# A change to a kernel

A Trainium2 kernel in raw Bass. Each change is traced through the code before it is run; then its result is given, and at the end why.

## The inputs

From the reference program:

~~~python
D_MODEL = 1024
BATCH = 1
SEQ = 512
DEPTH = 2
N_MIXERS = 3
POOL_WINDOWS = (2, 4, 8, 16)
POOL_GROUPS = len(POOL_WINDOWS)
POOL_GROUP_DIM = D_MODEL // POOL_GROUPS
SGU_CHUNK = 128
SGU_WIDTH = D_MODEL
SGU_HEAD_DIM = 128
SGU_HEADS = SGU_WIDTH // SGU_HEAD_DIM
MLA_HEADS = 16
MLA_Q_LORA = 256
MLA_KV_LORA = 128
MLA_NOPE = 128
MLA_ROPE = 64
MLA_V = 128
ROPE_THETA = 10000.0
Q_BLOCK = 128
D_FF = 4 * D_MODEL
RMS_EPS = 1e-6
LN_EPS = 1e-5
MAX_POS_OFFSET = 4096
N_POOL_LAYERS = len(range(0, DEPTH, N_MIXERS))
N_SGU_LAYERS = len(range(1, DEPTH, N_MIXERS))
N_MLA_LAYERS = len(range(2, DEPTH, N_MIXERS))
DEPTH_2 = 1
HEAD_DIM = 64
D_ATTN = D_MODEL // 2
D_RWKV = D_MODEL - D_ATTN
N_Q_HEADS = D_ATTN // HEAD_DIM
N_KV_HEADS = max(1, N_Q_HEADS // 4)
Q_PER_KV = N_Q_HEADS // N_KV_HEADS
D_KV = N_KV_HEADS * HEAD_DIM
WINDOW = 128
BLOCK = 128
N_BUCKETS = 32
MAX_DISTANCE = 128
N_RWKV_HEADS = D_RWKV // HEAD_DIM
LORA_DECAY = 64
LORA_ICLR = 64
LORA_GATE = 128
def setup_inputs(seed=0):
    out = dict(first_inputs(seed))
    for name, value in second_inputs(seed + 1).items():
        if name != "x":
            out[name + "_2"] = value
    return out
def setup_inputs(seed=0):
    import zlib
    import numpy as np
    out = dict(_drawn_inputs(seed))
    spreads = {}
    factors = {'sgu_ln_g': 2.818,
     'sgu_ln_b': 8.0,
     'norm_mix_post_2': 3.461,
     'norm_ffn_pre_2': 3.413,
     'norm_ffn_post_2': 4.987,
     'sinks_2': 8.0,
     'ln_x_g_2': 4.145,
     'ln_x_b_2': 4.465,
     'conv_b_2': 3.446}
    for name, (base, spread) in spreads.items():
        noise = np.random.default_rng([zlib.crc32(name.encode()), seed]).standard_normal(out[name].shape)
        drawn = base * np.exp(spread * noise) if base else spread * noise
        out[name] = __import__('jax').numpy.asarray(drawn.astype(out[name].dtype))
    for name, factor in factors.items():
        out[name] = (out[name] * factor).astype(out[name].dtype)
    return out
~~~

## The kernel

This version passes the check below. Parts that the changes do not touch are left out, as marked.

~~~python
import math
from contextlib import ExitStack
import numpy as np
import concourse.bass as bass
from concourse import mybir
F32 = mybir.dt.float32
FR = mybir.dt.float32r
ACT = mybir.ActivationFunctionType
ALU = mybir.AluOpType
AX = mybir.AxisListType.X
P = 128
D = 1024
DT = D // P
T = 512
DFF = 4096
POOL_WINDOWS = (2, 4, 8, 16)
RMS_EPS = 1e-6
# ... lines 18 to 26 left out
VEC_AT = {}
_at = 0
for _name, _rows in VECS:
    VEC_AT[_name] = _at
# ... lines 31 to 40 left out
def constants():
    r = np.arange(P)
    row, col = r[:, None], r[None, :]
# ... lines 44 to 70 left out
SLABS = {"mlp0": 0, "sgu_in": 32, "sgu_out": 40, "mlp1": 44, "proj": 76, "w_out": 86, "ffn": 90}
N_SLABS = 138
GROUPS = {"mlp0": 0, "sgu_in": 12, "sgu_out": 16, "mlp1": 18, "proj": 30, "w_out": 35, "ffn": 37}
PROJ_TILES = ((18, 19, 10, 11), (12, 13, 4, 5), (0, 1, 2, 3), (6, 7, 8, 9), (14, 15, 16, 17))
UNITS = 8
LOOKED_AHEAD = 1
def emptied_by():
# ... lines 78 to 84 stand in the diff
        table.append([])
        for e in tiles:
# ... lines 87 to 101 left out
WIDE = wide_uses()
WIDE_AT = {use: x for x, use in enumerate(WIDE)}
WIDE_EMPTIER = {"values": "act", "scores": "dve", "pair_b": "dve", "pair_k": "dve", "rows": "act", "probs": "act",
                "gate": "act", "bonus": "dve", "attn": "act"}
WIDE_EMPTIED = [(WIDE_EMPTIER[name], sum(WIDE_EMPTIER[n] == WIDE_EMPTIER[name] for n, _ in WIDE[:x + 1]))
                for x, (name, _) in enumerate(WIDE)]
ADA_RING = 4
# ... lines 109 to 119 stand in the diff
    "act": ("silu_made", "table_made", "bs_copied", "v_rooted", "second_rooted", "scale_copied", "first_copied", "decay_copied", "rates_copied", "keys_squared",
            "key_norms_rooted", "o_squared", "o_rooted"),
# ... lines 122 to 136 left out
class Tally:
    def __init__(self, sem):
        self.sem, self.n = sem, 0
    def on(self, ins):
        ins.then_inc(self.sem, 1)
        self.n += 1
        return self.n
class Places:
    def __init__(self, nc):
        def keep(name, shape, dt=F32):
            return nc.alloc_sbuf_tensor(name, shape, dt)
        self.xT = keep("xT", [P, DT, T])
# ... lines 149 to 152 left out
        self.gain = keep("gain", [P, 48])
        self.rstd_diag = keep("rstd_diag", [P, 4, P])
        self.rstd_rows = keep("rstd_rows", [P, 4])
        self.scale_rows = keep("scale_rows", [P, 2, 4])
        self.tmp = keep("tmp", [P, 2, T])
        self.sink = keep("sink", [P, 8])
        self.c_act = keep("c_act", [P, DT])
# ... lines 160 to 165 stand in the diff
            def place(name, shape, dt=F32):
                return stack.enter_context(nc.sbuf_tensor(name, shape, dt, side=side) if side
                                           else nc.sbuf_tensor(name, shape, dt))
            return stack, place
        def rings(n):
            stack, place = stage(self)
# ... lines 172 to 175 left out
        s, place = stage(self)
# ... lines 177 to 187 left out
        early, place = stage(self)
        self.h_hi = place("h_hi", [P, DT, T], FR)
        self.h_lo = place("h_lo", [P, DT, T], FR)
        s, place = stage(self)
# ... lines 192 to 197 left out
        s, place = stage(self)
# ... lines 199 to 210 left out
        s, place = stage(self)
# ... lines 212 to 215 left out
        s, place = stage(self)
        self.lora = place("lora", [P, T])
        self.scale = place("scale", [P, T])
        s.close()
        mixer, place = stage(self, "right")
        self.ar = place("ar", [P, 4, 2, T])
        self.kkT = place("kkT", [P, 4, T])
        self.vvT = place("vvT", [P, 4, T])
        self.bT = place("bT", [P, 4, T])
        self.gT = place("gT", [P, 4, T])
        self.bonus = place("bonus", [P, 4, T])
# ... lines 227 to 233 left out
        s, place_s = stage(self, "right")
# ... lines 235 to 239 left out
        self.bias = place_brief("bias", [P, 8, 256])
# ... lines 241 to 243 left out
        late, place = stage(self)
        self.attnT = place("attnT", [P, 4, T])
        self.o_rows = place("o_rows", [P, 4, 8, 64])
        s, place_s = stage(self)
# ... lines 248 to 270 left out
        m_parts, place = stage(self)
        self.m_hi = place("m_hi", [P, DT, T], FR)
        self.m_lo = place("m_lo", [P, DT, T], FR)
        s, place_s = stage(self)
        self.o_sq = place_s("o_sq", [P, 4, 8, 64])
        self.gs = place_s("gs", [P, 2, 4, 8])
# ... lines 277 to 283 stand in the diff
        late.close()
        mixer.close()
        ring = rings(2)
        s, place = stage(self)
        self.f_hi = place("f_hi", [P, DT, T], FR)
# ... lines 289 to 305 stand in the diff
        return hi[:, s % 2], lo[:, s % 2]
# ... lines 307 to 311 left out
    def col(self, name, k):
        return self.vec[:, VEC_AT[name] + k:VEC_AT[name] + k + 1]
    def modv(self, layer, part, k):
        a = 54 * layer + 8 * part + k
        return self.mod[:, a:a + 1]
# ... lines 317 to 324 stand in the diff
    if norm in ADDED_ON_POOL:
        return "pool_added", 7 * ADDED_ON_POOL.index(norm) + k
    return "dve_added", sum(additions(n) for n in ADDED_ON_DVE[:ADDED_ON_DVE.index(norm)]) + k
def slab_sources(t):
    def block(w, k, cols):
        return w[512 * k:512 * k + 512, cols].rearrange("(k p) n -> p k n", p=P)
    def linear(w, kslabs, groups, k0=0):
# ... lines 332 to 336 left out
    def ffn():
        up, down = t["w_ffn_up_2"], t["w_ffn_down_2"]
        out = []
        for half in range(2):
# ... lines 341 to 377 left out
def sync_program(sy, t, out, m, sem):
    sy.dma_start(m.const[:, 0:P], t["const"][:, 0:P]).then_inc(sem("ident_in"), 16)
    sy.dma_start(m.vec_rows[:, :, :], t["vecs"].rearrange("(j p) n -> p j n", p=P)).then_inc(sem("vec_in"), 16)
# ... lines 381 to 390 left out
    for s, parts in enumerate(slab_sources(t)):
# ... lines 392 to 396 left out
        if len(parts) == 1:
            (cols, src), = parts
            for k in (0, 2):
                sy.dma_start(m.raw[:, s % 2, k:k + 2, cols], src[:, k:k + 2]).then_inc(sem(f"raw_in{s % 2}"), 16)
        else:
            for cols, src in parts:
                sy.dma_start(m.raw[:, s % 2, :, cols], src).then_inc(sem(f"raw_in{s % 2}"), 16)
        if s == SLABS["w_out"]:
# ... lines 405 to 415 stand in the diff
        engine, count = EMPTIED[group][n]
        te.wait_ge(sem(f"{engine}_emptied"), count)
    def slab(s, group, hi, lo, first, last, before_k=None, before_n=None, weights_stationary=True, k_outer=False, after_n=None):
# ... lines 419 to 441 left out
    def norm_mean(norm, squares):
        name, count = added(norm, additions(norm))
        te.wait_ge(sem(name), count)
        apart = norm in LAST_APART
        for j in range(4):
            mm = te.matmul(bank[:, 4, j:j + 1], squares[:, 3, P * j:P * j + P], m.mean_ones[:, 0:1], start=j == 0, stop=not apart,
                           skip_group_check=True)
        if apart:
            te.wait_ge(sem("squared"), 8 * norm + 8)
# ... lines 451 to 463 stand in the diff
        te.matmul(m.rstd_bank, ones[:, :], m.rstd_diag[:, :, :].rearrange("p j t -> p (j t)"),
                  start=True, stop=True).then_inc(sem("spread"), 1)
    def normed(norm, k):
        te.wait_ge(sem("normed_hi"), 8 * NORMED[norm] + k + 1)
        te.wait_ge(sem("normed_lo"), 8 * NORMED[norm] + k + 1)
# ... lines 469 to 471 left out
        mm = te.transpose(bank[:, 7, P * j:P * j + P], m.vec_rows[:, j], ident)
# ... lines 473 to 524 left out
                te.wait_ge(sem("x_mixed"), 2 * g - 1 + n)
# ... lines 526 to 538 left out
    def mlp(layer, norm, next_norm, u_hi, u_lo, sq, beside=None):
        s0, g0 = SLABS[f"mlp{layer}"], GROUPS[f"mlp{layer}"]
        norm_spread(norm)
        for half in range(2):
            for g in range(4):
                group, s = g0 + 6 * half + g, s0 + 16 * half + 2 * g
                for k in range(2):
                    def before_n(n):
# ... lines 547 to 549 left out
                            te.wait_ge(sem("x_mixed"), 8)
                    def before_k(kk):
# ... lines 552 to 554 left out
            for g in range(2):
                group, s = g0 + 6 * half + 4 + g, s0 + 16 * half + 8 + 4 * g
                for k in range(4):
                    def before_n(n):
                        emptied(group - 1, n)
                    def before_k(kk):
# ... lines 561 to 585 left out
    def two_slabs(name, g, hi, lo, before_k=None, weights_stationary=True, k_outer=False, beside=None):
        group, s = GROUPS[name] + g, SLABS[name] + 2 * g
        for k in range(2):
            def before_n(n):
# ... lines 590 to 681 left out
    def blocks(part):
# ... lines 683 to 686 left out
        for j in (2 * part, 2 * part + 1):
            tok = slice(P * j, P * j + P)
# ... lines 689 to 695 left out
    for place in range(5):
        group, s = GROUPS["proj"] + place, SLABS["proj"] + 2 * place
        for k in range(2):
            def before_n(n):
                emptied(group - 1, n)
            def before_k(kk):
# ... lines 702 to 723 left out
        n, half = divmod(it, 2)
# ... lines 725 to 731 left out
        mm.then_inc(sem("wide_full"), 1)
# ... lines 733 to 738 left out
        mm.then_inc(sem("wide_full"), 1)
    def values(it):
        n, half = divmod(it, 2)
        te.wait_ge(sem("wide_emptied_act"), WIDE_EMPTIED[WIDE_AT["probs", it]][1])
# ... lines 743 to 754 left out
        mm.then_inc(sem("wide_full"), 1)
    def pair(name, u, stationary):
        j, i0, slot = m.block(u)
        tok = slice(P * j, P * j + P)
# ... lines 759 to 762 left out
        mm.then_inc(sem("wide_full"), 1)
    def rows(u):
        j, i0, slot = m.block(u)
        tok = slice(P * j, P * j + P)
        b = wide("rows", u)
        te.wait_ge(sem("kend_made"), u + 1)
# ... lines 769 to 773 left out
        mm.then_inc(sem("wide_full"), 1)
    def key_values(u):
        slot = m.block(u)[2]
        te.wait_ge(sem("wide_emptied_dve"), WIDE_EMPTIED[WIDE_AT["pair_k", u]][1])
        te.wait_ge(sem("wide_emptied_act"), WIDE_EMPTIED[WIDE_AT["rows", u]][1])
# ... lines 779 to 789 left out
            te.wait_ge(sem("pt_made"), u)
# ... lines 791 to 852 left out
        te.wait_ge(sem("pt_made"), u + 1)
        before = 2 * u if c else 2 * (u - 2) + 1
# ... lines 855 to 874 left out
        mm.then_inc(sem("wide_full"), 1)
# ... lines 876 to 880 left out
        mm.then_inc(sem("wide_full"), 1)
# ... lines 882 to 885 left out
        mm.then_inc(sem("wide_full"), 1)
# ... lines 887 to 896 left out
    for u in range(UNITS):
# ... lines 898 to 920 left out
        step(u, 0)
# ... lines 922 to 927 stand in the diff
            mm = te.transpose(bank[:, 4 + i, P * j:P * j + P], m.o_rows[:, j].rearrange("p h d -> p (h d)")[:, P * i:P * i + P], ident)
# ... lines 929 to 932 left out
    for g in range(2):
        group, s = GROUPS["w_out"] + g, SLABS["w_out"] + 2 * g
        for k in range(2):
            def before_n(n):
# ... lines 937 to 953 stand in the diff
            group, s = g0 + 10 * half + i, s0 + 24 * half + 2 * i
            for k in range(2):
# ... lines 956 to 962 stand in the diff
            group, s = g0 + 10 * half + 8 + g, s0 + 24 * half + 16 + 4 * g
            for k in range(4):
                def before_n(n):
                    emptied(group - 1, n)
                def before_k(kk):
# ... lines 968 to 983 stand in the diff
    def split_to(until):
# ... lines 985 to 991 left out
    def emptied(group, n):
        engine, count = EMPTIED[group][n]
        se.wait_ge(sem(f"{engine}_emptied"), count)
    def full(last_slab, group, n):
        if n < 3:
            se.wait_ge(sem("tile_full"), 3 * group + n + 1)
# ... lines 998 to 1006 stand in the diff
        place = squares[:, (k - 1) % 3] if k else squares[:, 3]
        se.activation(place, src, ACT.Square).then_inc(sem("squared"), 1)
    def root(norm):
        se.wait_ge(sem("meaned"), norm + 1)
        se.activation(m.rstd_rows[:, :], bank[:, 4, 0:4], ACT.Sqrt, bias=m.eps[:, 0:1]).then_inc(sem("rooted"), 1)
    def normalise_hi(norm, hi, shift=None):
        for k in range(DT):
            se.wait_ge(sem("scaled"), 8 * NORMED[norm] + k + 1)
            if shift:
                ins = se.activation(hi[:, k], m.tmp[:, k % 2], ACT.Identity, bias=shift(k))
            else:
                ins = se.activation(hi[:, k], m.tmp[:, k % 2], ACT.Copy)
            ins.then_inc(sem("normed_hi"), 1)
# ... lines 1020 to 1042 left out
        se.activation(m.h[:, k, 16:], m.tmp[:, k % 2], ACT.Identity, bias=m.modv(0, 0, k)).then_inc(sem("h_made"), 1)
# ... lines 1044 to 1046 left out
    se.wait_ge(sem("x_mixed"), 8)
# ... lines 1048 to 1052 left out
        for half in range(2):
# ... lines 1054 to 1062 left out
                    se.activation(m.tmp[:, n % 2], bank[:, n], ACT.Relu).then_inc(sem("act_emptied"), 1)
# ... lines 1064 to 1092 left out
        place = m.tmp[:, (o - 1) % 2] if o else m.first_rstd
# ... lines 1094 to 1106 left out
        s, group = SLABS["sgu_in"] + 2 * g, GROUPS["sgu_in"] + g
# ... lines 1108 to 1120 left out
            se.activation(place, bank[:, n], ACT.Gelu).then_inc(sem("act_emptied"), 1)
# ... lines 1122 to 1176 left out
        s, group = SLABS["proj"] + 2 * place, GROUPS["proj"] + place
# ... lines 1178 to 1185 left out
                se.activation(dest[o], bank[:, n], ACT.Copy, scale=0.125 if o < 4 else 1.0).then_inc(sem("act_emptied"), 1)
# ... lines 1187 to 1202 left out
    se.wait_ge(sem("spread"), NORM_FINAL + 1)
# ... lines 1204 to 1222 left out
    def wide_full(name, u):
        x = WIDE_AT[name, u]
        se.wait_ge(sem("wide_full"), x + 1)
        return 2 * (x % 2)
    def exps(it, heads):
        n, half = divmod(it, 2)
# ... lines 1229 to 1231 left out
        for i in heads:
            ins = se.activation(m.scores[:, i, j0:], m.scores[:, i, j0:], ACT.Exp, bias=sm[:, 1, i:i + 1],
                                accum_out=sm[:, 3, i:i + 1])
# ... lines 1235 to 1241 left out
        se.activation(m.p_t[:, j0:].rearrange("p q i t -> p q (i t)"), bank[:, b + j0:b + 2], ACT.Copy).then_inc(sem("wide_emptied_act"), 1)
# ... lines 1243 to 1250 left out
                      flat[:, 768:1024].rearrange("p (i h d) -> p i h d", i=2, h=2), ACT.Copy).then_inc(sem("wide_emptied_act"), 1)
# ... lines 1252 to 1255 left out
    def out_copy(u):
# ... lines 1257 to 1259 left out
        to = m.o_rows[:, j, 2 * i0:2 * i0 + 4].rearrange("p (i h) d -> p h i d", h=2)
# ... lines 1261 to 1272 left out
    se.activation(m.v_rows[:, :, :], bank[:, b].rearrange("p (n d) -> p n d", n=4), ACT.Copy).then_inc(sem("wide_emptied_act"), 1)
# ... lines 1274 to 1276 left out
    for u in range(UNITS):
# ... lines 1278 to 1291 left out
        else:
            for part in range(2):
                b = wide_full("gate", part)
                se.activation(m.gT[:, 2 * part:2 * part + 2], bank[:, b:b + 2], ACT.Copy).then_inc(sem("wide_emptied_act"), 1)
        if u % 2:
            n = u // 2
# ... lines 1298 to 1333 stand in the diff
        for i in range(8):
            s, group = s0 + 2 * i, g0 + i
            split_to(s + 2)
            for n in range(4):
# ... lines 1338 to 1341 left out
                se.activation(m.conv[:, n], bank[:, n], ACT.Identity, scale=m.col("conv_w_2", 128 + place),
                              bias=m.col("conv_b_2", place)).then_inc(sem("conv_started"), 1)
            split_to(s + 3)
            for n in range(2):
                tile = 16 * half + 2 * i + n
                emptied(group, n)
                se.activation(m.conv[:, n], m.conv[:, n], ACT.Gelu_apprx_tanh).then_inc(sem("gate_made"), 1)
                se.wait_ge(sem("f_made"), tile + 1)
                se.activation(m.u3_hi[:, 2 * i + n], m.conv[:, n], ACT.Copy).then_inc(sem("f_hi_made"), 1)
        for g in range(2):
            s, group = s0 + 16 + 4 * g, g0 + 8 + g
            for k in range(4):
# ... lines 1354 to 1369 stand in the diff
def vector_program(ve, t, m, sem):
    bank, ident = m.bank, m.ident
    own = Tally(sem("dve_step"))
# ... lines 1373 to 1385 left out
    def emptied(group, n):
        engine, count = EMPTIED[group][n]
        ve.wait_ge(sem(f"{engine}_emptied"), count)
    def inverse_and_diagonal(norm):
        ve.wait_ge(sem("rooted"), norm + 1)
        n = own.on(ve.reciprocal(m.rstd_rows[:, :], m.rstd_rows[:, :]))
        ve.wait_ge(own.sem, n)
        ve.tensor_tensor(m.rstd_diag[:, :, :], ident.unsqueeze(1).broadcast_to([P, 4, P]),
                         m.rstd_rows[:, :].unsqueeze(2).broadcast_to([P, 4, P]), ALU.mult).then_inc(sem("diag_made"), 1)
    def add_square(norm, k, squares):
        before = 8 * norm + k + 1
        ve.wait_ge(sem("squared"), before)
        if k > 1:
            name, count = added(norm, k - 1)
            ve.wait_ge(sem(name), count)
        ve.tensor_tensor(squares[:, 3], squares[:, 3], squares[:, (k - 1) % 3], ALU.add).then_inc(sem("dve_added"), 1)
    def normalise_lo(norm, src, lo, hi, gain, shift=None):
        at = 8 * NORMED[norm]
        ve.wait_ge(sem("spread"), norm + 1)
        def scale(k):
            if k >= 2:
                ve.wait_ge(sem("normed_hi"), at + k - 1)
                ve.wait_ge(sem("normed_lo"), at + k - 1)
            ve.scalar_tensor_tensor(out=m.tmp[:, k % 2], in0=src[:, k], scalar=gain(k), in1=m.rstd_bank,
                                    op0=ALU.mult, op1=ALU.mult).then_inc(sem("scaled"), 1)
        scale(0)
        for k in range(DT):
            if k + 1 < DT:
                scale(k + 1)
            ve.wait_ge(sem("scaled"), at + k + 1)
            ve.wait_ge(sem("normed_hi"), at + k + 1)
            if shift:
                ins = ve.scalar_tensor_tensor(out=lo[:, k], in0=m.tmp[:, k % 2], scalar=shift(k), in1=hi[:, k].bitcast(F32),
                                              op0=ALU.add, op1=ALU.subtract)
            else:
                ins = ve.tensor_tensor(lo[:, k], m.tmp[:, k % 2], hi[:, k].bitcast(F32), ALU.subtract)
            ins.then_inc(sem("normed_lo"), 1)
# ... lines 1423 to 1447 left out
        return ve.scalar_tensor_tensor(out=m.gain[:, at:at + 8], in0=m.mod[:, scale_at:scale_at + 8], scalar=1.0,
                                       in1=m.vec[:, norm_at:norm_at + 8], op0=ALU.add, op1=ALU.mult)
# ... lines 1450 to 1462 left out
    ve.wait_ge(sem("spread"), 1)
    for k in range(DT):
        if k >= 2:
            ve.wait_ge(sem("h_made"), k - 1)
        ve.scalar_tensor_tensor(out=m.tmp[:, k % 2], in0=m.xT[:, k], scalar=m.gain[:, k:k + 1], in1=m.rstd_bank,
                                op0=ALU.mult, op1=ALU.mult).then_inc(sem("h_scaled"), 1)
# ... lines 1469 to 1476 left out
        ve.scalar_tensor_tensor(out=m.pooled[:, 2 * g:2 * g + 2], in0=source[:, :, 16:], scalar=1.0 / POOL_WINDOWS[g], in1=hg,
                                op0=ALU.mult, op1=ALU.subtract)
        inv_count = m.cst("pool_inv", 16 * g, 16).unsqueeze(1).broadcast_to([P, 2, 16])
        ve.wait_ge(sem("h_made"), 8)
# ... lines 1481 to 1488 left out
                                    op0=ALU.mult, op1=ALU.add).then_inc(sem("x_mixed"), 1)
# ... lines 1490 to 1520 left out
    def mlp(layer, norm, next_norm, gain, shift, u_hi, u_lo, sq, beside=None):
# ... lines 1522 to 1524 left out
        for half in range(2):
# ... lines 1526 to 1530 left out
                    ve.wait_ge(sem("act_emptied"), EMPTIED[g0 + 6 * half + g][n][1])
# ... lines 1532 to 1553 left out
                                            op0=ALU.mult, op1=ALU.add).then_inc(sem("dve_emptied"), 1)
# ... lines 1555 to 1564 left out
        ve.scalar_tensor_tensor(out=m.h_lo[:, o], in0=m.xT[:, o], scalar=m.gain[:, 40 + o:41 + o], in1=m.h_hi[:, o].bitcast(F32),
                                op0=ALU.mult, op1=ALU.subtract).then_inc(sem("gained_lo"), 1)
# ... lines 1567 to 1648 left out
        s, group = SLABS["sgu_out"] + 2 * g, GROUPS["sgu_out"] + g
# ... lines 1650 to 1658 left out
                                    op0=ALU.mult, op1=ALU.add).then_inc(sem("dve_emptied"), 1)
# ... lines 1660 to 1694 left out
                                        in1=dest[o][:, 1:], op0=ALU.mult, op1=ALU.add).then_inc(sem("dve_emptied"), 1)
# ... lines 1696 to 1718 left out
    def keys_decayed():
# ... lines 1720 to 1726 left out
        for i in range(4):
            ins = ve.tensor_tensor(kk4[:, i, :, 1:], kk4[:, i, :, 1:], cum4[:, i, :, 0:63], ALU.mult)
# ... lines 1729 to 1735 left out
    def r_decayed():
        for i in range(4):
            ve.wait_ge(sem("dve_emptied"), EMPTIED[GROUPS["proj"] + 3][i][1])
            ins = ve.tensor_tensor(m.rT[:, i], m.rT[:, i], m.cum[:, i], ALU.mult)
        ins.then_inc(sem("r_decayed"), 1)
    def inverses(high, low):
# ... lines 1742 to 1744 left out
        for r in range(high, low - 1, -1):
# ... lines 1746 to 1751 left out
            ins = ve.tensor_tensor(m.y[:, 0:r, r:32], m.y[:, 0:r, r:32], part, ALU.subtract)
# ... lines 1753 to 1759 left out
        ve.tensor_tensor(m.bT[:, n], bank[:, n], m.scale[:, :], ALU.mult).then_inc(sem("dve_emptied"), 1)
# ... lines 1761 to 1764 left out
        ve.scalar_tensor_tensor(out=dest[o][:, 1:], in0=m.bT[:, n, 0:T - 1], scalar=m.col("rwkv_shift_mix_2", o - 6),
                                in1=dest[o][:, 1:], op0=ALU.mult, op1=ALU.add).then_inc(sem("first_shifted"), 1)
# ... lines 1767 to 1827 left out
    def wide_full(name, u):
# ... lines 1829 to 1872 left out
    def unit_ends(u):
        j, i0, slot = m.block(u)
        tok = slice(P * j, P * j + P)
# ... lines 1876 to 1880 left out
        for c in range(2):
            b, at = ((4, 256), (5, 256))[c]
            ins = ve.tensor_tensor(m.pt[:, :, c], m.pdiag[:, :, c], bank[:, b, at:at + 128].rearrange("p (i k) -> p i k", i=2), ALU.add)
# ... lines 1884 to 1894 left out
    for u in range(UNITS):
# ... lines 1896 to 1912 left out
        if u + 2 == UNITS:
            ve.wait_ge(sem("blocks_in"), 128)
            for i in range(4):
                ins = ve.scalar_tensor_tensor(out=m.bonus[:, i], in0=m.rT[:, i], scalar=m.col("r_k_2", i), in1=m.kkT[:, i],
# ... lines 1917 to 1939 left out
    ve.wait_ge(sem("wide_emptied_act"), WIDE_EMPTIED[WIDE_AT["gate", 1]][1])
    n = own.on(ve.tensor_tensor(m.oT[:, :, :], m.oT[:, :, :], m.bonus[:, :, :], ALU.add))
    ve.wait_ge(own.sem, n)
    ve.tensor_tensor(m.oT[:, :, :], m.oT[:, :, :], m.gT[:, :, :], ALU.mult).then_inc(sem("o_gated"), 1)
    ve.wait_ge(sem("mix_hi"), 1)
    ve.tensor_tensor(m.m_lo[:, 0:4], m.attnT[:, :, :], m.m_hi[:, 0:4].bitcast(F32), ALU.subtract).then_inc(sem("mix_lo"), 1)
# ... lines 1946 to 1971 stand in the diff
        for i in range(8):
            s, group = s0 + 2 * i, g0 + i
# ... lines 1974 to 1983 left out
            for n in range(2):
# ... lines 1985 to 1987 left out
                ve.tensor_tensor(m.conv[:, n], m.conv[:, n], m.conv[:, 2 + n], ALU.mult).then_inc(sem("f_made"), 1)
                ve.wait_ge(sem("f_made"), tile + 1)
                ve.wait_ge(sem("f_hi_made"), tile + 1)
                ve.tensor_tensor(m.u3_lo[:, 2 * i + n], m.conv[:, n], m.u3_hi[:, 2 * i + n].bitcast(F32), ALU.subtract).then_inc(sem("f_lo_made"), 1)
        for g in range(2):
            s, group = s0 + 16 + 4 * g, g0 + 8 + g
# ... lines 1994 to 2017 stand in the diff
    ge.dma_start(m.sink[:, :], t["sinks_2"].broadcast_to([P, 8])).then_inc(sem("rel_in"), 16)
    ge.dma_start(m.pool_w[:, :, :, :].rearrange("p g k n -> p (g k) n"),
                 t["pool_w"][0].rearrange("g (k p) n -> p (g k) n", p=P)).then_inc(sem("pool_w_in"), 16)
    def add_square(norm, k, squares):
        ge.wait_ge(sem("squared"), 8 * norm + k + 1)
        if k > 1:
            name, count = added(norm, k - 1)
            ge.wait_ge(sem(name), count)
        ge.tensor_tensor(squares[:, 3], squares[:, 3], squares[:, (k - 1) % 3], ALU.add).then_inc(sem("pool_added"), 1)
    for k in range(1, DT):
        add_square(NORM_MIX0, k, m.pooled[:, 0:4])
    ge.wait_ge(sem("table_made"), MILESTONE["table_made"])
    ge.dma_start(t["scratch"], m.pooled[0:8, 7, 0:384]).then_inc(sem("table_out"), 16)
    ge.wait_ge(sem("set_up"), MILESTONE["set_up"])
# ... lines 2032 to 2038 stand in the diff
        while w < POOL_WINDOWS[g]:
            if w > 1:
                ge.wait_ge(sem("windowed"), count)
            ge.tensor_tensor(m.sums[:, a, :, 16:], source[:, :, 16:], source[:, :, 16 - w:16 + T - w], ALU.add).then_inc(sem("windowed"), 1)
# ... lines 2043 to 2079 left out
    def unit_scaled(u):
# ... lines 2081 to 2086 left out
        for q, src in enumerate((m.kkT, m.bT)):
            ins = ge.tensor_tensor(m.kend[:, q].rearrange("p i (c s) -> p i c s", c=2),
                                   src[:, i0:i0 + 2, P * j:P * j + P].rearrange("p i (c s) -> p i c s", c=2),
                                   pc.unsqueeze(3).broadcast_to([P, 2, 2, 64]), ALU.mult)
        ins.then_inc(sem("kend_made"), 1)
        if u:
            ge.wait_ge(sem("pt_made"), u)
        ge.tensor_tensor(m.pdiag[:, :, :, :], m.cst("ident64").unsqueeze(1).unsqueeze(1).broadcast_to([P, 2, 2, 64]),
                         pc.unsqueeze(3).broadcast_to([P, 2, 2, 64]), ALU.mult).then_inc(sem("pdiag_made"), 1)
    ge.wait_ge(sem("slab_used"), SLABS["w_out"])
# ... lines 2097 to 2102 stand in the diff
    scalar_program(nc.scalar, t, m, sem)
    vector_program(nc.vector, t, m, sem)
# ... lines 2105 to 2111 left out
def laid_out(inputs):
# ... lines 2113 to 2117 left out
    w_in, w_out = arrays["w_in_2"].copy(), arrays["w_out_2"].copy()
# ... lines 2119 to 2142 left out
~~~

## The check

Each version is built for the chip and then run in the instruction-level simulator with its race detector on. The run must end, and the outputs must be finite and agree with the reference within bounds. A version can fail by a data race, a semaphore race, a deadlock, NaN or inf, wrong values, a read of memory that it has not written, or a refusal by the build. The simulator fills memory that was never written with NaN and refuses most reads of bytes that still belong to an earlier tile.

## Change 1, to the kernel above

~~~diff
--- before.py
+++ after.py
@@ -78,7 +78,7 @@
     mlp = (["act"] * 4 + ["dve"] * 2) * 2
     groups = [[e] * 4 for e in mlp + ["act"] * 4 + ["dve"] * 2 + mlp]
     groups += [["act" if o < 6 else "dve" for o in tiles] for tiles in PROJ_TILES]
-    groups += [["act"] * 4] * 2 + [["dve"] * 4] * 20
+    groups += [["dve"] * 4] * 22
     count = {"act": 0, "dve": 0}
     table = []
     for tiles in groups:
@@ -109,11 +109,11 @@
 ADA_ON_DVE = (0, 2, 3, 5, 6, 7, 9, 10, 11)
 ADA_ON_PE = (1, 4, 8)
 ADA1_LOADS = 24
-NORM_MIX0, NORM_MLP0, NORM_MIX1, NORM_MLP1, NORM_FINAL, NORM_POST, NORM_FFN, NORM_LAST = range(8)
+NORM_MIX0, NORM_MLP0, NORM_MIX1, NORM_MLP1, NORM_FINAL = range(5)
 ADDED_ON_POOL = (NORM_MIX0,)
-ADDED_ON_DVE = (NORM_MLP0, NORM_MIX1, NORM_MLP1, NORM_FINAL, NORM_POST, NORM_LAST)
+ADDED_ON_DVE = (NORM_MLP0, NORM_MIX1, NORM_MLP1, NORM_FINAL)
 NORM_PROJ = "proj"
-NORMED = {NORM_MLP0: 0, NORM_MIX1: 1, NORM_MLP1: 2, NORM_PROJ: 3, NORM_FFN: 4}
+NORMED = {NORM_MLP0: 0, NORM_MIX1: 1, NORM_MLP1: 2, NORM_PROJ: 3}
 MILESTONES = {
     "pe": ("vec_turned", "looked_up", "ws_turned", "bs_spread", "ws_summed", "second_meaned", "scale_spread", "decay_full", "rates_full",
             "key_norms_full", "key_norms_turned"),
@@ -160,6 +160,7 @@
         self.mean_ones = keep("mean_ones", [P, P])
         self.ones = keep("ones", [P, P])
         self.eps = keep("eps", [P, 3])
+        self.row_ms = keep("row_ms", [P, 5, 4])
         self.bank = nc.alloc_psum_tensor("bank", [P, 8, 512], F32)
         def stage(to, side=None):
             stack = ExitStack()
@@ -277,7 +278,7 @@
         self.oT = place_s("oT", [P, 4, T])
         s.close()
         s, place_s = stage(self)
-        self.mixed = place_s("mixed", [P, DT, T])
+        self.mixed = place_s("mixed", [P, 4, D])
         s.close()
         m_parts.close()
         ring.close()
@@ -289,17 +290,17 @@
         self.f_lo = place("f_lo", [P, DT, T], FR)
         self.u3_hi = place("u3_hi", [P, 16, T], FR)
         self.u3_lo = place("u3_lo", [P, 16, T], FR)
-        self.f = place("f", [P, DT, T])
+        self.f = place("f", [P, 4, D])
         self.conv = place("conv", [P, 4, T])
-        s.close()
-        s, place = stage(self)
-        self.sq_f = place("sq_f", [P, DT, T])
-        self.rows_out = place("rows_out", [P, 4, D])
+        self.last_g = place("last_g", [P, D])
         s.close()
         self.ident = self.cst("ident")
         self.rstd_bank = self.bank[:, 5]
         self.rT = self.ar[:, :, 1]
         self.kk = self.ar[:, :, 0]
+        self.x_before = self.ar[:, :, :, :].rearrange("p i a t -> p i (a t)")
+        self.x_rows2 = self.xT[:, :, :].rearrange("p (n k) t -> p n (k t)", n=4)
+        self.post_g, self.pre_g = (self.bT[:, 2 * q:2 * q + 2].rearrange("p i t -> p (i t)") for q in range(2))
         self.first_rstd = self.rstd_diag[:, :, :].rearrange("p j t -> p (j t)")
     def ring(self, s):
         hi, lo = self.rings[0 if s < SLABS["w_out"] else 1 if s < SLABS["ffn"] else 2]
@@ -317,8 +318,7 @@
     def ada_slot(self, g):
         n = g % ADA_RING
         return self.ada_ring[:, n] if n < ADA_RING - 1 else self.x_rows[:, :, :].rearrange("p j (a n) -> p (j a) n", a=2)
-LAST_APART = (NORM_MIX1, NORM_MLP1, NORM_POST, NORM_LAST)
-SUMMED_ON_PE = (NORM_FFN,)
+LAST_APART = (NORM_MIX1, NORM_MLP1)
 def additions(norm):
     return 6 if norm in LAST_APART else 7
 def added(norm, k):
@@ -405,11 +405,10 @@
             bias_in(sy, t, m, sem)
         elif s == SLABS["w_out"] + 1:
             inverses_in(sy, t, m, sem)
-    for half in range(2):
-        cols = slice(512 * half, 512 * half + 512)
-        sy.wait_ge(sem("rows_turned_out"), 4 * half + 4)
-        sy.dma_start(out[0].rearrange("(j p) n -> p j n", p=P)[:, :, cols], m.rows_out[:, :, cols]).then_inc(sem("stored"), 16)
-    sy.wait_ge(sem("stored"), 32)
+    for n in range(4):
+        sy.wait_ge(sem("x_finished"), n + 1)
+        sy.dma_start(out[0, P * n:P * n + P], m.f[:, n]).then_inc(sem("stored"), 16)
+    sy.wait_ge(sem("stored"), 64)
 def tensor_program(te, t, m, sem):
     bank, ident, ones = m.bank, m.ident, m.ones
     def emptied(group, n):
@@ -451,13 +450,6 @@
             for j in range(4):
                 mm = te.matmul(bank[:, 4, j:j + 1], squares[:, 0, P * j:P * j + P], m.mean_ones[:, 0:1], start=False, stop=True,
                                skip_group_check=True)
-        mm.then_inc(sem("meaned"), 1)
-    def norm_mean_of_all(norm, squares):
-        for k in range(DT):
-            te.wait_ge(sem("squared"), 8 * norm + k + 1)
-            for j in range(4):
-                mm = te.matmul(bank[:, 4, j:j + 1], squares[:, k, P * j:P * j + P], m.mean_ones[:, 0:1], start=k == 0 and j == 0,
-                               stop=k == DT - 1, skip_group_check=True)
         mm.then_inc(sem("meaned"), 1)
     def norm_spread(norm):
         te.wait_ge(sem("diag_made"), norm + 1)
@@ -922,6 +914,18 @@
         if u % 2:
             attn_back(u // 2)
     step(UNITS - 1, 1)
+    def x_to_rows(j):
+        if j >= 2:
+            te.wait_ge(sem("x_rowed"), j - 1)
+        else:
+            te.wait_ge(sem("wide_emptied_act"), WIDE_EMPTIED[WIDE_AT["attn", 3]][1])
+            te.wait_ge(sem("wide_emptied_dve"), WIDE_EMPTIED[WIDE_AT["bonus", 1]][1])
+        te.wait_ge(sem("x_final"), DT)
+        for k in range(DT):
+            mm = te.transpose(bank[:, 2 * (j % 2) + k // 4, P * (k % 4):P * (k % 4) + P], m.xT[:, k, P * j:P * j + P], ident)
+        mm.then_inc(sem("x_to_rows"), 1)
+    for j in range(4):
+        x_to_rows(j)
     te.wait_ge(sem("o_scaled"), MILESTONE["o_scaled"])
     for i in range(4):
         for j in range(4):
@@ -937,17 +941,19 @@
                 if g:
                     emptied(group - 1, n)
                 else:
-                    te.wait_ge(sem("wide_emptied_act"), WIDE_EMPTIED[WIDE_AT["attn", 3]][1])
-                    te.wait_ge(sem("wide_emptied_dve"), WIDE_EMPTIED[WIDE_AT["bonus", 1]][1])
+                    te.wait_ge(sem("x_rowed"), 3 + n // 2)
             def before_k(kk):
                 mix_ready(4 * k + kk)
             slab(s + k, group, m.m_hi[:, 4 * k:4 * k + 4], m.m_lo[:, 4 * k:4 * k + 4], k == 0, k == 1,
-                 before_k if g == 0 else None, before_n, k_outer=g == 0 and k == 0)
-    squares = m.ar[:, :, :, :].rearrange("p i a t -> p (i a) t")
-    norm_mean(NORM_POST, squares)
-    norm_spread(NORM_POST)
-    norm_mean_of_all(NORM_FFN, squares)
-    norm_spread(NORM_FFN)
+                 before_k if g == 0 else None, before_n, weights_stationary=False, k_outer=g == 0 and k == 0)
+    for n in range(4):
+        te.wait_ge(sem("rows_normed"), n + 1)
+        if n >= 2:
+            te.wait_ge(sem("f_in_lo"), n - 1)
+        b = 4 + 2 * (n % 2)
+        for k in range(DT):
+            mm = te.transpose(bank[:, b + k // 4, P * (k % 4):P * (k % 4) + P], m.mixed[:, n, P * k:P * k + P], ident)
+        mm.then_inc(sem("h_turned"), 1)
     s0, g0 = SLABS["ffn"], GROUPS["ffn"]
     for half in range(2):
         for i in range(8):
@@ -956,7 +962,9 @@
                 def before_n(n):
                     emptied(group - 1, n)
                 def before_k(kk):
-                    normed(NORM_FFN, 4 * k + kk)
+                    if k == 0 and kk == 0:
+                        te.wait_ge(sem("f_in_hi"), 4)
+                        te.wait_ge(sem("f_in_lo"), 4)
                 slab(s + k, group, m.f_hi[:, 4 * k:4 * k + 4], m.f_lo[:, 4 * k:4 * k + 4], k == 0, k == 1,
                      before_k if half == 0 and i == 0 else None, before_n)
         for g in range(2):
@@ -968,16 +976,7 @@
                     te.wait_ge(sem("f_hi_made"), 16 * half + 4 * k + kk + 1)
                     te.wait_ge(sem("f_lo_made"), 16 * half + 4 * k + kk + 1)
                 slab(s + k, group, m.u3_hi[:, 4 * k:4 * k + 4], m.u3_lo[:, 4 * k:4 * k + 4], k == 0, k == 3,
-                     before_k if g == 0 else None, before_n, k_outer=g == 0 and k == 0)
-    norm_mean(NORM_LAST, m.conv)
-    norm_spread(NORM_LAST)
-    for k in range(DT):
-        te.wait_ge(sem("x_finished"), k + 1)
-        if k >= 2:
-            te.wait_ge(sem("rows_turned_out"), k - 1)
-        for j in range(4):
-            mm = te.transpose(bank[:, 6 + k % 2, P * j:P * j + P], m.xT[:, k, P * j:P * j + P], ident)
-        mm.then_inc(sem("x_turned_back"), 1)
+                     before_k if g == 0 else None, before_n, weights_stationary=False, k_outer=g == 0 and k == 0)
 def scalar_program(se, t, m, sem):
     bank = m.bank
     made = {"slabs": 0}
@@ -998,9 +997,6 @@
         else:
             se.wait_ge(sem("slab_used"), last_slab + 1)
     def square(norm, k, src, squares):
-        if norm in SUMMED_ON_PE:
-            se.activation(squares[:, k], src, ACT.Square).then_inc(sem("squared"), 1)
-            return
         if k >= 4:
             name, count = added(norm, k - 3)
             se.wait_ge(sem(name), count)
@@ -1298,36 +1294,59 @@
             b = wide_full("attn", n)
             se.activation(m.attnT[:, :, P * n:P * n + P], bank[:, b].rearrange("p (i t) -> p i t", i=4), ACT.Copy).then_inc(sem("wide_emptied_act"), 1)
     out_copy(UNITS - 1)
+    def x_rowed(j):
+        if j == 0:
+            se.wait_ge(sem("pt_made"), UNITS)
+        se.wait_ge(sem("x_to_rows"), j + 1)
+        b = 2 * (j % 2)
+        se.activation(m.x_before[:, j], bank[:, b:b + 2].rearrange("p b t -> p (b t)"), ACT.Copy).then_inc(sem("x_rowed"), 1)
+    x_rowed(0)
+    x_rowed(1)
     se.wait_ge(sem("o_centred"), MILESTONE["o_centred"])
     o32, q32 = (a[:, :, :, :].rearrange("p j h d -> p (j h) d") for a in (m.o_rows, m.o_sq))
     se.activation(q32, o32, ACT.Square).then_inc(sem("o_squared"), 1)
+    x_rowed(2)
+    x_rowed(3)
     var = m.gs[:, 1].rearrange("p j h -> p (j h)")
     se.wait_ge(sem("o_varied"), MILESTONE["o_varied"])
     se.activation(var, var, ACT.Sqrt, scale=1.0 / 64, bias=m.eps[:, 2:3]).then_inc(sem("o_rooted"), 1)
     se.activation(m.m_hi[:, 0:4], m.attnT[:, :, :], ACT.Copy).then_inc(sem("mix_hi"), 1)
     se.wait_ge(sem("o_gated"), MILESTONE["o_gated"])
     se.activation(m.m_hi[:, 4:8], m.oT[:, :, :], ACT.Copy).then_inc(sem("mix_hi"), 1)
-    squares = m.ar[:, :, :, :].rearrange("p i a t -> p (i a) t")
     se.wait_ge(sem("mix_lo"), 2)
+    def post_rooted(n):
+        se.wait_ge(sem("post_squared"), 5 + n)
+        if n == 0:
+            se.wait_ge(sem("post_half"), 1)
+        se.activation(m.row_ms[:, 1, n:n + 1], m.row_ms[:, 1, n:n + 1], ACT.Sqrt, scale=1.0 / D,
+                      bias=m.row_ms[:, 0, n:n + 1]).then_inc(sem("post_rooted"), 1)
+    def ffn_rooted(n):
+        se.wait_ge(sem("x_mixed2"), n + 1)
+        se.activation(m.kkT[:, 0:2].rearrange("p i t -> p (i t)"), m.x_rows2[:, n], ACT.Square, accum_out=m.row_ms[:, 2, n:n + 1]).then_inc(sem("ffn_squared"), 1)
+        se.wait_ge(sem("ffn_squared"), n + 1)
+        se.activation(m.row_ms[:, 2, n:n + 1], m.row_ms[:, 2, n:n + 1], ACT.Sqrt, scale=1.0 / D, bias=m.eps[:, 0:1]).then_inc(sem("ffn_rooted"), 1)
+    def f_in_hi(n):
+        se.wait_ge(sem("h_turned"), n + 1)
+        b = 4 + 2 * (n % 2)
+        se.activation(m.f_hi[:, :, P * n:P * n + P], bank[:, b:b + 2].rearrange("p b (k t) -> p (b k) t", t=P), ACT.Copy).then_inc(sem("f_in_hi"), 1)
     for g in range(2):
         s, group = SLABS["w_out"] + 2 * g, GROUPS["w_out"] + g
         for k in range(2):
             split_to(s + k + 1)
-            if g and k == 0:
-                for o in range(4):
-                    emptied(group - 1, o)
-                    square(NORM_POST, o, m.mixed[:, o], squares)
         for n in range(4):
             full(s + 1, group, n)
+            se.activation(m.kkT[:, n], bank[:, n], ACT.Square, accum_out=m.row_ms[:, g, n:n + 1]).then_inc(sem("post_squared"), 1)
             if g:
-                square(NORM_POST, 4 + n, bank[:, n], squares)
-            se.activation(m.mixed[:, 4 * g + n], bank[:, n], ACT.Copy).then_inc(sem("act_emptied"), 1)
-    root(NORM_POST)
-    for k in range(DT):
-        se.wait_ge(sem("x_mixed2"), k + 1)
-        square(NORM_FFN, k, m.xT[:, k], squares)
-    root(NORM_FFN)
-    normalise_hi(NORM_FFN, m.f_hi)
+                post_rooted(n)
+                if n:
+                    ffn_rooted(n - 1)
+    f_in_hi(0)
+    ffn_rooted(3)
+    for n in range(1, 4):
+        f_in_hi(n)
+    def last_squared(g, n):
+        emptied(GROUPS["ffn"] + 18 + g, n)
+        se.activation(m.conv[:, n], m.f[:, n, 512 * g:512 * g + 512], ACT.Square, accum_out=m.row_ms[:, 3 + g, n:n + 1]).then_inc(sem("last_squared"), 1)
     for half in range(2):
         s0, g0 = SLABS["ffn"] + 24 * half, GROUPS["ffn"] + 10 * half
         split_to(s0 + 1)
@@ -1354,16 +1373,15 @@
                 split_to(s + k + 1)
                 if half and g and k == 0:
                     se.wait_ge(sem("f_lo_made"), 32)
-                    for o in range(4):
-                        emptied(group - 1, o)
-                        square(NORM_LAST, o, m.f[:, o], m.conv)
-    for o in range(4, 8):
-        emptied(GROUPS["ffn"] + 19, o - 4)
-        square(NORM_LAST, o, m.f[:, o], m.conv)
-    root(NORM_LAST)
-    for k in range(DT):
-        se.wait_ge(sem("x_turned_back"), k + 1)
-        se.activation(m.rows_out[:, :, P * k:P * k + P], bank[:, 6 + k % 2].rearrange("p (j f) -> p j f", j=4), ACT.Copy).then_inc(sem("rows_turned_out"), 1)
+                    for n in range(4):
+                        last_squared(0, n)
+    for n in range(4):
+        last_squared(1, n)
+        se.wait_ge(sem("last_squared"), 5 + n)
+        if n == 0:
+            se.wait_ge(sem("last_half"), 1)
+        se.activation(m.row_ms[:, 4, n:n + 1], m.row_ms[:, 4, n:n + 1], ACT.Sqrt, scale=1.0 / D,
+                      bias=m.row_ms[:, 3, n:n + 1]).then_inc(sem("last_rooted"), 1)
 def proj_dest(m):
     return ([m.qT[:, i] for i in range(4)] + [m.kT[:, :], m.vT[:, :]] + [m.rT[:, i] for i in range(4)] +
             [m.kkT[:, i] for i in range(4)] + [m.vvT[:, i] for i in range(4)] + [m.zT[:, i] for i in range(2)])
@@ -1946,26 +1964,59 @@
     ve.wait_ge(sem("o_gated"), MILESTONE["o_gated"])
     ve.wait_ge(sem("mix_hi"), 2)
     ve.tensor_tensor(m.m_lo[:, 4:8], m.oT[:, :, :], m.m_hi[:, 4:8].bitcast(F32), ALU.subtract).then_inc(sem("mix_lo"), 1)
-    squares = m.ar[:, :, :, :].rearrange("p i a t -> p (i a) t")
+    cols = [slice(512 * g, 512 * g + 512) for g in range(2)]
+    def post_gained(g, n):
+        ve.wait_ge(sem("post_squared"), 4 * g + n + 1)
+        if g == 0 and n == 0:
+            ve.wait_ge(sem("gains_in"), 32)
+        ve.tensor_tensor(m.mixed[:, n, cols[g]], bank[:, n], m.post_g[:, cols[g]], ALU.mult).then_inc(sem("dve_emptied"), 1)
+    def x_mixed(n):
+        ve.wait_ge(sem("post_rooted"), n + 1)
+        a = own.on(ve.reciprocal(m.row_ms[:, 1, n:n + 1], m.row_ms[:, 1, n:n + 1]))
+        ve.wait_ge(own.sem, a)
+        emptied(GROUPS["w_out"] + 1, n)
+        ve.wait_ge(sem("x_rowed"), 4)
+        ve.scalar_tensor_tensor(out=m.x_rows2[:, n], in0=m.mixed[:, n], scalar=m.row_ms[:, 1, n:n + 1], in1=m.x_before[:, n],
+                                op0=ALU.mult, op1=ALU.add).then_inc(sem("x_mixed2"), 1)
+    def h_made(n):
+        ve.wait_ge(sem("ffn_rooted"), n + 1)
+        a = own.on(ve.reciprocal(m.row_ms[:, 2, n:n + 1], m.row_ms[:, 2, n:n + 1]))
+        ve.wait_ge(own.sem, a)
+        ve.wait_ge(sem("x_mixed2"), n + 1)
+        ve.scalar_tensor_tensor(out=m.mixed[:, n], in0=m.x_rows2[:, n], scalar=m.row_ms[:, 2, n:n + 1], in1=m.pre_g,
+                                op0=ALU.mult, op1=ALU.mult).then_inc(sem("rows_normed"), 1)
+    def f_in_lo(n):
+        ve.wait_ge(sem("f_in_hi"), n + 1)
+        b, tok = 4 + 2 * (n % 2), slice(P * n, P * n + P)
+        ve.tensor_tensor(m.f_lo[:, :, tok], bank[:, b:b + 2].rearrange("p b (k t) -> p (b k) t", t=P),
+                         m.f_hi[:, :, tok].bitcast(F32), ALU.subtract).then_inc(sem("f_in_lo"), 1)
     for g in range(2):
         s = SLABS["w_out"] + 2 * g
         for k in range(2):
             split_to(s + k + 1)
             if g and k == 0:
-                for o in range(1, 4):
-                    add_square(NORM_POST, o, squares)
-    for o in range(4, 7):
-        add_square(NORM_POST, o, squares)
-    inverse_and_diagonal(NORM_POST)
-    ve.wait_ge(sem("spread"), NORM_POST + 1)
-    for k in range(DT):
-        n = own.on(ve.scalar_tensor_tensor(out=m.mixed[:, k], in0=m.mixed[:, k], scalar=m.col("norm_mix_post_2", k), in1=m.rstd_bank,
-                                           op0=ALU.mult, op1=ALU.mult))
-        ve.wait_ge(own.sem, n)
-        ve.wait_ge(sem("x_final"), k + 1)
-        ve.tensor_tensor(m.xT[:, k], m.xT[:, k], m.mixed[:, k], ALU.add).then_inc(sem("x_mixed2"), 1)
-    inverse_and_diagonal(NORM_FFN)
-    normalise_lo(NORM_FFN, m.xT, m.f_lo, m.f_hi, lambda k: m.col("norm_ffn_pre_2", k))
+                ve.wait_ge(sem("post_squared"), 4)
+                ve.tensor_scalar(m.row_ms[:, 0], m.row_ms[:, 0], 1.0 / D, RMS_EPS, ALU.mult, ALU.add).then_inc(sem("post_half"), 1)
+        for n in range(4):
+            post_gained(g, n)
+            if g:
+                x_mixed(n)
+                if n:
+                    h_made(n - 1)
+    f_in_lo(0)
+    h_made(3)
+    for n in range(1, 4):
+        f_in_lo(n)
+    def last_gained(g, n):
+        ve.wait_ge(sem("last_squared"), 4 * g + n + 1)
+        ve.tensor_tensor(m.f[:, n, cols[g]], m.f[:, n, cols[g]], m.last_g[:, cols[g]], ALU.mult).then_inc(sem("last_gained"), 1)
+    def finished(n):
+        ve.wait_ge(sem("last_rooted"), n + 1)
+        a = own.on(ve.reciprocal(m.row_ms[:, 4, n:n + 1], m.row_ms[:, 4, n:n + 1]))
+        ve.wait_ge(own.sem, a)
+        ve.wait_ge(sem("last_gained"), 5 + n)
+        ve.scalar_tensor_tensor(out=m.f[:, n], in0=m.f[:, n], scalar=m.row_ms[:, 4, n:n + 1], in1=m.x_rows2[:, n],
+                                op0=ALU.mult, op1=ALU.add).then_inc(sem("x_finished"), 1)
     for half in range(2):
         s0, g0 = SLABS["ffn"] + 24 * half, GROUPS["ffn"] + 10 * half
         split_to(s0 + 1)
@@ -1994,24 +2045,22 @@
             for k in range(4):
                 split_to(s + k + 1)
                 if half and g and k == 0:
-                    for o in range(1, 4):
-                        add_square(NORM_LAST, o, m.conv)
+                    ve.wait_ge(sem("last_squared"), 4)
+                    ve.tensor_scalar(m.row_ms[:, 3], m.row_ms[:, 3], 1.0 / D, RMS_EPS, ALU.mult, ALU.add).then_inc(sem("last_half"), 1)
+                    ve.wait_ge(sem("last_g_in"), 16)
+                    for n in range(4):
+                        last_gained(0, n)
             for n in range(4):
-                o = 4 * g + n
                 full(s + 3, group, n)
                 if half == 0:
-                    ve.tensor_copy(m.f[:, o], bank[:, n]).then_inc(sem("dve_emptied"), 1)
+                    ve.tensor_copy(m.f[:, n, cols[g]], bank[:, n]).then_inc(sem("dve_emptied"), 1)
                 else:
-                    ve.tensor_tensor(m.f[:, o], m.f[:, o], bank[:, n], ALU.add).then_inc(sem("dve_emptied"), 1)
-                    if g and n:
-                        add_square(NORM_LAST, o - 1, m.conv)
-    inverse_and_diagonal(NORM_LAST)
-    ve.wait_ge(sem("spread"), NORM_LAST + 1)
-    for k in range(DT):
-        n = own.on(ve.scalar_tensor_tensor(out=m.f[:, k], in0=m.f[:, k], scalar=m.col("norm_ffn_post_2", k), in1=m.rstd_bank,
-                                           op0=ALU.mult, op1=ALU.mult))
-        ve.wait_ge(own.sem, n)
-        ve.tensor_tensor(m.xT[:, k], m.xT[:, k], m.f[:, k], ALU.add).then_inc(sem("x_finished"), 1)
+                    ve.tensor_tensor(m.f[:, n, cols[g]], m.f[:, n, cols[g]], bank[:, n], ALU.add).then_inc(sem("dve_emptied"), 1)
+                    if g:
+                        if n:
+                            finished(n - 1)
+                        last_gained(1, n)
+    finished(3)
 def gpsimd_program(ge, t, m, sem):
     ge.dma_start(m.rel[0:32, :], t["rel_bias_2"]).then_inc(sem("rel_in"), 16)
     ge.dma_start(m.pooled[0:33, 6, 0:384], t["buckets"]).then_inc(sem("rel_in"), 16)
@@ -2032,7 +2081,7 @@
     count = 0
     for g in range(4):
         source = m.h[:, 2 * g:2 * g + 2]
-        ge.wait_ge(sem("h_made"), 2 * g + 2)
+        ge.wait_ge(sem("rows_normed"), 2 * g + 2)
         if g:
             ge.wait_ge(sem("pooled_made"), g)
         a, w = 0, 1
@@ -2097,6 +2146,15 @@
     unit_scaled(0)
     for u in range(1, UNITS):
         unit_scaled(u)
+    def gain(to, name):
+        a = VEC_AT[name]
+        return ge.dma_start(to, t["vecs"][a:a + 8].rearrange("r n -> (r n)").unsqueeze(0).broadcast_to([P, D]))
+    ge.wait_ge(sem("kend_made"), UNITS)
+    ge.wait_ge(sem("wide_full"), WIDE_AT["pair_b", UNITS - 1] + 1)
+    gain(m.post_g, "norm_mix_post_2").then_inc(sem("gains_in"), 16)
+    gain(m.pre_g, "norm_ffn_pre_2").then_inc(sem("gains_in"), 16)
+    ge.wait_ge(sem("f_in_lo"), 4)
+    gain(m.last_g[:, :], "norm_ffn_post_2").then_inc(sem("last_g_in"), 16)
 def program(nc, t, out):
     m, sem = Places(nc), Sems(nc)
     tensor_program(nc.tensor, t, m, sem)
~~~

### Trace

1. Hunks in order.
- `emptied_by`: the w_out groups (35, 36) move from "act" to "dve"; 22 dve groups close the table.
- Norm names: NORM_POST, NORM_FFN and NORM_LAST go, with their entries in `ADDED_ON_DVE`, `NORMED`, `LAST_APART` and `SUMMED_ON_PE`.
- Places: `row_ms` [P,5,4] is added; `mixed` and `f` become [P,4,D]; `last_g` [P,D] is added; `sq_f` and `rows_out` go; views `x_before` (ar), `x_rows2` (xT), `post_g`/`pre_g` (bT) appear.
- Sync: four stores from `m.f[:, n]` wait on `x_finished`.
- TensorE: `x_to_rows` uses banks 0 to 3; w_out and the FFN down product become row-major; transposes of `mixed` go to banks 4 to 7; the closing transposes go.
- ScalarE: `x_rowed`, squares with `accum_out`, roots, `f_in_hi`, `last_squared`.
- VectorE: `post_gained`, `x_mixed`, `h_made`, `f_in_lo`, `last_gained`, `finished`.
- GpSimd: the window loop's wait changes from `h_made` to `rows_normed`; three broadcast gain loads are appended.

2. The table. Groups 0 to 34 are unchanged, so their counts stay. The old tail was 2 act plus 20 dve groups and the new one is 22 dve groups, the same length. The w_out increments are now `post_gained`'s `.then_inc(sem("dve_emptied"), 1)`, four for each g. The act increments for `m.mixed` are gone with their engine's entries. The counts agree.

3. Sizes. `mixed` was 8*512*4 = 16 KiB and is now 4*1024*4 = 16 KiB; `f` likewise. `row_ms` adds 80 bytes and `last_g` adds 4 KiB in the last stage, while the closing stage of 32 KiB (`sq_f`, `rows_out`) is dropped. The rest of the total is in lines left out, so no sum can be formed.

4. x turned to rows. `x_to_rows(0)` waits for the last "attn" and "bonus" uses, then for `x_final` at 8, and fills banks 0 and 1. `x_to_rows(1)` fills banks 2 and 3. j = 2 waits `x_rowed` at 1 and j = 3 at 2, which is the evacuation of the same pair. ScalarE writes `m.x_before[:, j]`, that is `ar[:, j]`, after `pt_made` at 8. w_out tile n = 0 waits `x_rowed` at 3 and n = 2 waits at 4, matching banks 0 and 1, then 2 and 3. This is consistent.

5. w_out rows. For g = 0, n = 0, ScalarE squares bank 0 and raises `post_squared` to 1; `post_gained(0, 0)` waits for 1 and then reads bank 0, so the two engines do not touch that bank together. For g = 1, n = 3 the wait is 8, again after ScalarE's square. TensorE's next write waits for `dve_emptied`, which follows both reads. `post_gained(0, 0)` has another line: `if g == 0 and n == 0: ve.wait_ge(sem("gains_in"), 32)`. Its increments come only from GpSimd's two appended loads, 16 each, so 32 is reachable only if GpSimd gets there. That must be followed.

6. Where `rows_normed` is raised. The only printed increment is in VectorE's new function: `out=m.mixed[:, n] ... .then_inc(sem("rows_normed"), 1)`, in `h_made(n)`, called for n = 0, 1, 2 inside the g = 1 loop and then `h_made(3)`. That gives at most 4. All four calls come after `post_gained(0, 0)` in VectorE's program.
TensorE waits on it at `n + 1`, so 1 to 4, which fits.

7. What GpSimd now waits for. In the window loop: `ge.wait_ge(sem("rows_normed"), 2 * g + 2)`.
- g = 0 needs 2.
- g = 1 needs 4.
- g = 2 needs 6.
- g = 3 needs 8.

This loop works on `source = m.h[:, 2 * g:2 * g + 2]`, the first layer's normed activations, written by ScalarE's `m.h[:, k, 16:]` lines that raise `h_made` to 8. The new value range would fit `h_made`, not `rows_normed`. Is there any other producer of `rows_normed`? None is printed, and the diff introduces the name, so a left-out line of the earlier version raising it is not to be expected.

8. The cycle, from printed lines. GpSimd stops at g = 0 with `rows_normed` at 0. Its program order puts the window loop before `unit_scaled`, and both before `gain(m.post_g, ...)` with `gains_in`. VectorE cannot pass `post_gained(0, 0)` until `gains_in` is 32. VectorE cannot reach `h_made(0)` before that. Hence `rows_normed` stays 0 and both wait for ever. Even without the first trip, g = 2 asks for 6 of a semaphore that ends at 4.

9. Does it bite earlier? GpSimd's `m.sums` additions raise `windowed`, and VectorE's pooling divides windows of those sums; the exact wait lies in lines 1469 to 1476, left out. ScalarE waits `x_mixed` at 8 just after the h loop, and TensorE's mlp does the same, so the whole kernel most likely stalls in layer 0. The verdict does not depend on this, because step 8 closes without it. The Trainium skill's page on debugging hangs names an unsatisfiable set of semaphore waits as a usual kernel-level cause, which is this shape.

10. Could another fault be met sooner? Before the window loop GpSimd's work (rel loads, `add_square`, scratch store) is untouched. The other engines' code up to layer 0's pooling is untouched apart from dropped branches: `SUMMED_ON_PE` left `square` together with its definition, and `norm_mean_of_all` has no printed remaining caller. The reads of `m.h` no longer wait for `h_made` directly, but GpSimd never passes its wait to make them.

11. The new operands, briefly.
- `accum_out=m.row_ms[:, g, n:n + 1]` is a [P,1] fp32 column in SBUF.
- VectorE's `f_in_lo` has one PSUM input, `bank`, and one from SBUF, which the PSUM page allows.
- The gain loads use a step-0 source, and a source may repeat.
- `m.bT` is overwritten after `kend_made` at 8 and after the last "pair_b" `wide_full`.
- `post_rooted` takes its bias from `row_ms[:, 0]` after `post_half`.
- `last_squared` precedes `last_gained` over the same cols, by the wait `4 * g + n + 1`.

No build refusal shows in these lines.

12. Weighing. The remaining doubts (stage overlap of `bT`, `ar` and `kkT` with the last stage's tiles, and space) concern late code that no engine reaches. The GpSimd wait on `rows_normed` fails on every schedule, and it stands at the beginning of the kernel. The forecast is a deadlock, with GpSimd stuck at its first window trip.

Verdict before the run: it deadlocks (chance of passing: 2 in 100).

### Result

The version deadlocked.

~~~text
DeadlockException: Deadlock detected!
simulate(): machine quiescent with 9 timeline(s) still parked — deadlock:
  Core 0: DVE waits for PL, PL waits for DVE.
  Core 0: DVE is stuck at I-10949 (TensorScalarPtr, kernel.py:1495): windowed (Sem223) is 0 and must be >= 1. PL I-13750 (TensorTensor, kernel.py:2091) would add 1, but PL is stuck at it; 9 more instructions would add to it.
  Core 0: PL is stuck at I-13750 (TensorTensor, kernel.py:2091): rows_normed (Sem185) is 0 and must be >= 2. DVE I-13069 (TensorScalarPtr, kernel.py:1986) would add 1, but comes 1212 instructions after I-10949, where DVE is stuck; 3 more instructions would add to it.
  Core 0: SP is stuck at I-13910 (DMACopy, kernel.py:389): ada_step (Sem112) is 32 and must be >= 40. DVE I-10957 (TensorScalarPtr, kernel.py:1458) would add 1, but comes 4 instructions after I-10949, where DVE is stuck; 39 more instructions would add to it.
  Core 0: ACT is stuck at I-9154 (EventSemaphore, just before kernel.py:1032): ada_rowed (Sem109) is 2 and must be >= 3. PE I-190 (Matmult, kernel.py:479) would add 1, but comes 27 instructions after I-158, where PE is stuck.
  Core 0: PE is stuck at I-158 (EventSemaphore, just before kernel.py:492): mod_made (Sem120) is 4 and must be >= 7. DVE I-10974 (TensorTensor, kernel.py:1464) would add 1, but comes 13 instructions after I-10949, where DV
~~~

## Trying a fix

Steps 7 and 8 of the trace found this fault: PL's parked TensorTensor is the first window addition behind the changed wait, with rows_normed (Sem185) at 0 against 2, and DVE's windowed wait at 0 against 1 is step 9's earlier stall. The window loop has to count h_made again.

~~~diff
--- before.py
+++ after.py
@@ -2082,5 +2082,5 @@
     for g in range(4):
         source = m.h[:, 2 * g:2 * g + 2]
-        ge.wait_ge(sem("rows_normed"), 2 * g + 2)
+        ge.wait_ge(sem("h_made"), 2 * g + 2)
         if g:
             ge.wait_ge(sem("pooled_made"), g)
~~~

With h_made, which ScalarE raises to 8 before the mix, GpSimd's window trips need 2, 4, 6 and 8, so each is reachable and orders the reads of m.h. GpSimd then reaches the gain loads. The rest of the change has never run: overlap of last_g or of bT, ar and kkT with late tiles, and the row layout, stay open. The printed waits there agree, so a pass is the likelier outcome. Chance of passing: 85 in 100.

The patched version passed the check.

The run confirms that `h_made` ends the deadlock and that the change's later code then passes in the simulator; the patched version was not run on a chip. The patch cures the fault: the wait again follows ScalarE's writes of the blocks that `source` reads. It adds no extra order and gives up only the renamed wait, no overlap and no part of the new row layout. No other printed place needs the same mending.

## Why change 1 failed

The deciding rule comes from the code and the message: a wait can never be met when increments that it needs to reach its count lie behind an instruction that needs what the waiter does only after that wait. Before the change these lines were protected by `h_made`, raised by ScalarE once per `m.h[:, k, 16:]` without any need of the window sums. A chip would hang too; the Trainium skill's page on debugging hangs lists unsatisfiable semaphore waits as a cause.

The trace in hindsight. The forecast was right, and steps 6 to 8 decided it. The cycle of step 8 runs through `gains_in`, which is valid but is not the one met first; step 9's stall in layer 0, called "most likely" because the wait on `windowed` is left out, is what the message reports. Step 12 counts space among the doubts that concern "late code that no engine reaches"; that is wrong, since a lack of space would be met at the build, before any engine runs. The deadlocked version was built, which settles space. The doubt on stage overlap is answered in the simulator by the patched version, which differs only in the wait.

To carry over. When a change renames the semaphore of a wait, list every increment of the new one: check that their total reaches the largest value waited for, and that none which a wait needs to reach its count stands behind an instruction that needs what the waiter does only after that wait.
